# A change to a kernel

A Trainium2 kernel in raw Bass. Each change is traced through the code before it is run; then its result is given, and at the end why.

## The inputs

From the reference program:

~~~python
D_MODEL = 1024
BATCH = 1
SEQ = 256
DEPTH = 2
N_MIXERS = 2
N_SELF_HEADS = 12
N_MEM_HEADS = 4
HEAD_DIM = 64
SELF_WIDTH = N_SELF_HEADS * HEAD_DIM
MEM_WIDTH = N_MEM_HEADS * HEAD_DIM
MIX_WIDTH = SELF_WIDTH + MEM_WIDTH
N_MEM = 256
D_FF = -(-8 * D_MODEL // (3 * 256)) * 256
FOX_Q_BLOCK = 128
MOBA_BLOCK = 256
MOBA_TOPK = 3
MOBA_Q_CHUNK = 32
N_FOX_LAYERS = (DEPTH + 1) // 2
N_MOBA_LAYERS = DEPTH // 2
FOX_PROJ = 3 * SELF_WIDTH + N_SELF_HEADS + MEM_WIDTH
MOBA_PROJ = 3 * SELF_WIDTH + MEM_WIDTH
NEG = -1e30
RMS_EPS = 1e-6
DEPTH_2 = 1
CHUNK = 64
Q_BLOCK = 128
EPS = 1e-6
MLA_HEADS = 8
QK_NOPE = 64
QK_ROPE = 32
QK_HEAD = QK_NOPE + QK_ROPE
V_HEAD = 64
Q_LORA = 256
KV_LORA = 128
ROPE_THETA = 10000.0
LRU_WIDTH = 1024
LRU_BLOCKS = 8
LRU_BW = LRU_WIDTH // LRU_BLOCKS
CONV_WIDTH = 4
LRU_C = 8.0
PEER_HEADS = 8
N_KEYS = 128
N_EXPERTS = N_KEYS * N_KEYS
PEER_DKEY = 256
PEER_HALF = PEER_DKEY // 2
PEER_TOPK = 16
TOKEN_BLOCK = 128
_drawn_inputs = setup_inputs
def setup_inputs(seed=0):
    out = dict(first_inputs(seed))
    for name, value in second_inputs(seed + 1).items():
        if name != "x":
            out[name + "_2"] = value
    return out
def setup_inputs(seed=0):
    import zlib
    import numpy as np
    out = dict(_drawn_inputs(seed))
    spreads = {}
    factors = {'norm_mix': 3.374,
     'norm_mem': 8.0,
     'b_ada_2': 2.693,
     'norm1_g_2': 8.0,
     'q_a_norm_g_2': 8.0,
     'kv_a_norm_g_2': 8.0,
     'q_norm_g_2': 8.0,
     'k_norm_g_2': 8.0,
     'conv_b_2': 5.206,
     'b_rg_2': 30.474,
     'b_ig_2': 21.498,
     'norm2_g_2': 44.634}
    for name, (base, spread) in spreads.items():
        noise = np.random.default_rng([zlib.crc32(name.encode()), seed]).standard_normal(out[name].shape)
        drawn = base * np.exp(spread * noise) if base else spread * noise
        out[name] = __import__('jax').numpy.asarray(drawn.astype(out[name].dtype))
    for name, factor in factors.items():
        out[name] = (out[name] * factor).astype(out[name].dtype)
    return out
~~~

## The kernel

This version passes the check below. Parts that the changes do not touch are left out, as marked.

~~~python
from contextlib import ExitStack
import numpy as np
import concourse.bass as bass
from concourse import mybir
P = 128
T = 256
NB = T // P
D = 1024
KC = D // P
FF = 2816
NF = FF // P
HEADS = 12
ITEMS = 32
DH = 64
QKH = 96
# ... lines 16 to 39 left out
LAYER_TILES = [21, 20]
PAIRS = 4
# ... lines 42 to 59 left out
    for layer in range(2):
        at, gate = LAYER_AT[layer], 1 - layer
# ... lines 62 to 85 left out
    steps, at = [], 0
# ... lines 87 to 95 left out
LAT_AT = sum(LAYER_TILES) + 2 * PAIRS + 2 * (KC + 3 * NF)
LX_AT = LAT_AT + 3
# ... lines 98 to 113 left out
COLS = {}
# ... lines 115 to 119 left out
    COLS[_name] = _at
    _at += _n
N_COLS = _at
CONST = {}
_at = 0
for _name, _n in (("ident", P), ("ones", T), ("causal", T), ("chunked", T), ("dist", T),
# ... lines 126 to 129 left out
def two_blocks(nc, wstream, x_t, mem_t, cols, const, head_gains, c_rows, positions, w_krope, w_uq, w_ukv,
               w_rg, w_ig, sub_keys, w_ada, expert_u, expert_v, out):
    with ExitStack() as ctx:
        def sb(name, shape, dt=F32):
            return ctx.enter_context(nc.sbuf_tensor(name, shape, dt))
        def beneath(name, shape):
            with nc.sbuf_tensor(name, shape, F32R) as t:
                return [t[:, a] for a in range(shape[1])]
        def sem(name):
            return ctx.enter_context(nc.semaphore(name))
        ring = sb("ring", [P, RING * D])
        X = sb("X", [P, KC, T])
        X2L, = beneath("x2_lo", [P, 1, KC, T])
        XN = sb("XN", [P, KC, T])
        rope_split, = beneath("rope_split", [P, 1, 2, KC, ROPE])
        WKRH, WKRL = rope_split[:, 0], rope_split[:, 1]
        WKR = rope_split
        MEM = sb("MEM", [P, KC, T])
        RECH, = beneath("rec_hi", [P, 1, KC, T])
        SQ = sb("SQ", [P, KC, T])
        attn_split, = beneath("attn_split", [P, 1, 4, KC, T])
# ... lines 151 to 156 stand in the diff
        V = attn[:, 6144:8192].rearrange("p (b e) -> p b e", b=NB)
        HT = attn[:, 2048:4096].rearrange("p (c t) -> p c t", c=KC)
        HH = MEMH
        early_splits = beneath("early_splits", [P, 2, 2 * D])
        late_f32r, = beneath("late_f32r", [P, 1, 4, KC, T])
# ... lines 162 to 166 left out
        XH, XL = beneath("x_split", [P, 2, KC, T])
# ... lines 168 to 171 left out
        X2H, = beneath("x2_hi", [P, 1, KC, T])
        ada = sb("ada", [P, 2 * D])
        ada_parts = [ada[:, 0:D], ada[:, D:2 * D], late[:, 5120:6144]]
        FH, FL = beneath("product_split", [P, 2, 2, T])
# ... lines 176 to 190 left out
        col = sb("col", [P, N_COLS])
        gains = sb("gains", [P, 2, QKH])
        cs = late[:, 4096:5120]
        pos_i = sb("pos_i", [P, NB], I32)
# ... lines 195 to 197 left out
        HL, = beneath("heads_lo", [P, 1, KC, T])
        wrg = sb("wrg", [P, KC, P])
        wig = sb("wig", [P, KC, P])
        key_split, = beneath("key_split", [P, 1, 2 * D])
        subk = sb("subk", [P, 16, NKEYS])
        RS = sb("RS", [P, T])
        RM = sb("RM", [P, T])
        mod = sb("mod", [P, 48])
# ... lines 206 to 208 left out
        gs1 = sb("gs1", [P, 8])
        gs2 = sb("gs2", [P, 8])
# ... lines 211 to 214 left out
        MG = [latw[:, c * T:(c + 1) * T] for c in range(10)]
        MG += [w[:, 2 * c:2 * c + 2, :].rearrange("p c t -> p (c t)") for w in (wrg, wig) for c in range(4)][:6]
        Y = attn[:, 4096:6144].rearrange("p (c t) -> p c t", c=KC)
        DG = soft[:, 0:2 * T]
# ... lines 219 to 224 stand in the diff
        hs8 = sb("hs8", [P, 4, 16])
        spl = sb("spl", [P, 5, 8])
        QQ = [(ada if j < 8 else latw)[:, (j % 8) * T:(j % 8 + 1) * T] for j in range(16)]
        S = mid[:, 0:4096]
# ... lines 229 to 232 left out
        XNAT = ring[:, 0:2048].rearrange("p (b d) -> p b d", b=NB)
# ... lines 234 to 238 left out
        tk = SQ[:, :, :].rearrange("p c t -> p (c t)")
# ... lines 240 to 252 left out
        ones = con[:, CONST["ones"]:CONST["ones"] + T]
# ... lines 254 to 260 left out
        PS = ctx.enter_context(nc.psum_tensor("PS", [P, 8, 512], F32))
        H2N = [PS[:, 4 + 2 * b:6 + 2 * b, :].rearrange("p a e -> p (a e)") for b in range(NB)]
        unit_landed = [sem(f"unit_landed{s}") for s in range(RING)]
        units_begun = sem("units_begun")
        hi_ready = sem("hi_ready")
        split_begun = sem("split_begun")
        mh_ready, ml_ready = sem("mh_ready"), sem("ml_ready")
        xh_ready, xl_ready = sem("xh_ready"), sem("xl_ready")
# ... lines 269 to 275 left out
        ada_used = sem("ada_used")
        x_updated = sem("x_updated")
        tile_for = {"act": sem("tile_for_act"), "vec": sem("tile_for_vec"), "res": sem("tile_for_residual"),
                    "std": sem("sum_for_std")}
        took = {"act": sem("act_took"), "vec": sem("vec_took"), "res": x_updated, "std": sem("std_ready")}
        residual_squared, summed = sem("residual_squared"), sem("summed")
        squared, normed, mem_normed = sem("squared"), sem("normed"), sem("mem_normed")
        vec_step, act_step = sem("vec_step"), sem("act_step")
# ... lines 284 to 288 left out
        sums_set, pair_sums, root, mean_ready, diag_set, spread, rs_copied = (
            sem("sums_set"), sem("pair_sums"), sem("root"), sem("mean_ready"), sem("diag_set"), sem("spread"), sem("rs_copied"))
# ... lines 291 to 294 left out
        query_made, query_scaled = sem("query_made"), sem("query_scaled")
        krope_set, qk_squared = sem("krope_set"), sem("qk_squared")
        gate_scaled, up_scaled = sem("gate_scaled"), sem("up_scaled")
        gate_ready, up_ready, silu_done, ff_ready, down_done = (
# ... lines 299 to 304 stand in the diff
            sem("conv_ready"), sem("decay_ready"), sem("one_m_ready"), sem("root_ready"), sem("rec_ready"))
        y_ready, g2diag = sem("y_ready"), sem("g2diag")
        idx_ready, best_ready, gexp_ready, prob_ready, dot_ready, gelu_ready, w_ready = (
# ... lines 308 to 319 left out
            def due(s, k=1):
                awaited[s.name] = awaited.get(s.name, 0) + k
                return awaited[s.name]
            def one(s, k=1):
                made[s.name] = made.get(s.name, 0) + k
                return 1
            def own(s):
                return made[s.name]
# ... lines 328 to 338 left out
        def hi_of(u):
            return split_of(u)[:, 0:D]
        def lo_of(u):
            return split_of(u)[:, D:2 * D]
# ... lines 343 to 367 left out
        def _(sp):
# ... lines 369 to 376 left out
            for layer in range(2):
                at = LAYER_AT[layer]
                for u in range(at, at + PROJ_UNITS[layer]):
# ... lines 380 to 385 left out
                    if u >= RING:
                        sp.wait_ge(units_begun, u - RING + 1)
                    load(u, order[u])
                at += PROJ_UNITS[layer]
                with sp.Fori(0, 3 * NF // RING) as i:
                    for m in range(RING):
                        sp.wait_ge(units_begun, i * RING + (at + m - RING + 1))
# ... lines 393 to 461 left out
        def _(pe):
            due, one, own = counts()
            free = {}
            made = {"act": 0, "vec": 0, "res": 0, "std": 0}
            unit = [0]
            def begin(bank):
                if bank in free:
                    pe.wait_ge(*free[bank])
            def handed(bank, by):
                made[by] += 1
                free[bank] = (took[by], made[by])
                return 1
# ... lines 474 to 505 left out
            def proj(bank, u, x, waits=(None, None)):
                begin(bank)
                mm = split_T(PS[:, bank, 0:T], u, None, x[0], x[1], *waits)
                mm.then_inc(tile_for["act"], handed(bank, "act"))
# ... lines 510 to 539 left out
            def keep_busy(times, bank=6):
                for _ in range(times):
                    pe.matmul(PS[:, bank, 0:T], ident, ones, start=True, stop=True)
# ... lines 543 to 614 left out
            def first_block(layer):
# ... lines 616 to 675 left out
                for c in range(HELD + 1):
                    mm = out_part(bank["wo", c], out_at + c, PAIR_ORDER[7 if c < HELD else EARLY:], last=True, signal=c > 0)
                    mm.then_inc(tile_for["res"], handed(bank["wo", c], "res"))
                for c in range(HELD + 1, KC):
# ... lines 680 to 682 left out
                    mm.then_inc(tile_for["res"], handed(bank["wo", c], "res"))
            def feed_forward(layer):
# ... lines 685 to 700 left out
                def down(f, par, u, i, first=False, last=False):
                    pe.wait_ge(fh_ready, f + (base + 1))
                    pe.wait_ge(fl_ready, f + (base + 1))
                    pe.wait_ge(hi_ready, u + 1 if i is None else i * RING + (u + 1))
                    pe.wait_ge(units_begun, u + 1 if i is None else i * RING + (u + 1))
                    for o in range(KC):
                        out_o = PS[:, 4 + o // 2, (o % 2) * T:(o % 2 + 1) * T]
                        whi, wlo = (w[:, o * P:(o + 1) * P] for w in (hi_of(u), lo_of(u)))
                        mm = pe.matmul(out_o, whi, FH[:, par, :], start=first and o % 2 == 0, stop=False,
                                       skip_group_check=True)
                        if o == 0:
                            mm.then_inc(split_begun, 1)
# ... lines 713 to 720 left out
                for by in made:
                    pe.wait_ge(took[by], made[by])
# ... lines 723 to 735 left out
                for bank in range(4):
                    free[bank] = (ff_ready, base + NF)
# ... lines 738 to 744 left out
            norm_sum(0, SQ, KC, units=start_units)
            start_busy(2)
            norm_sum(3, XN, KC, units=start_units)
            start_busy(4)
            for layer in range(2):
# ... lines 750 to 779 stand in the diff
                for b in range(NB):
                    at = 2 * b * ROPE
                    pe.matmul(PS[:, ROPE_BANK, at:at + 2 * ROPE].rearrange("p (s e) -> p s e", s=2),
                              X2H[:, c, b * P:(b + 1) * P], WKR[:, :, c, :],
                              start=b == 0 and c == 0, stop=False, skip_group_check=True)
                    mm = pe.matmul(PS[:, ROPE_BANK, at:at + ROPE], X2L[:, c, b * P:(b + 1) * P], WKRH[:, c, :],
                                   start=False, stop=c == KC - 1, skip_group_check=True)
                if c == KC - 1:
                    mm.then_inc(tile_for["act"], handed(ROPE_BANK, "act"))
                if c == 3:
                    pe.wait_ge(squared, due(squared, 3))
                    norm_sum(4, SQ, 2, k=0)
                    norm_sum(5, SQ[:, 2:3, :], 1, k=0)
            pe.wait_ge(lora_normed, due(lora_normed, 3))
            pe.wait_ge(latent_loaded, 16 * 4)
            for b in range(NB):
                for g in range(2):
                    at = bank["uq", 2 * b + g]
                    begin(at)
                    for k in range(2):
                        mm = pe.matmul(PS[:, at, 0:384], HT[:, 3 + k, b * P:(b + 1) * P],
                                       wuq[:, k, g * 384:(g + 1) * 384], start=(k == 0), stop=(k == 1))
                    mm.then_inc(tile_for["act"], handed(at, "act"))
            for b in range(NB):
                for g in range(2):
# ... lines 805 to 808 left out
                    mm.then_inc(tile_for["act"], handed(at, "act"))
            for c in range(KC):
                proj(bank["gate", c], GATE2_AT + c, x2)
            for c in range(KC):
# ... lines 813 to 817 left out
                mm.then_inc(tile_for["act"], handed(at, "act"))
# ... lines 819 to 832 left out
            for j in range(4):
                u = WA_AT + j
                for o in range(2):
                    at = bank["wa", 2 * j + o]
                    begin(at)
                    if o == 0:
                        pe.wait_ge(hi_ready, u + 1)
                        pe.wait_ge(units_begun, u + 1)
                    for q, (w, low) in enumerate(((hi_of(u), 0), (lo_of(u), 0), (hi_of(u), 4))):
                        for k in range(4):
                            mm = pe.matmul(PS[:, at, 0:T], w[:, (4 * o + k) * P:(4 * o + k + 1) * P], MEMH[:, low + k, :],
                                           start=q == 0 and k == 0, stop=q == 2 and k == 3)
                            if o == 0 and q == 0 and k == 0:
                                mm.then_inc(split_begun, 1)
                    mm.then_inc(tile_for["vec"], handed(at, "vec"))
            for c in range(KC):
# ... lines 849 to 851 left out
                mm.then_inc(tile_for["vec"], handed(at, "vec"))
            for c in range(KC):
# ... lines 854 to 856 left out
                mm.then_inc(tile_for["res"], handed(at, "res"))
            unit[0] = SPLIT_UNITS
            due(normed, 5 * KC)
            def key_scores(h, bank, blocks=range(NB)):
# ... lines 861 to 866 left out
                mm.then_inc(tile_for["act"], handed(bank, "act"))
# ... lines 868 to 979 left out
        def _(act):
# ... lines 981 to 985 left out
            def squares(src, chunks=KC, updated=None, dst=SQ):
                for c in range(chunks):
                    if updated is not None:
                        act.wait_ge(updated, due(updated))
                    act.activation(dst[:, c, :], src[:, c, :], ACT.Square).then_inc(squared, 1)
# ... lines 991 to 995 left out
            def split_hi(u, i=None):
                if u >= SPLIT_UNITS:
                    return
                v = 16 * (u // RING + 1)
                act.wait_ge(unit_landed[u % RING], v if i is None else i * 16 + v)
                if u >= SPLITS and not fills_wait(u):
                    act.wait_ge(split_begun, u - 1 if i is None else i * RING + (u - 1))
                act.activation(hi_of(u), raw(u), ACT.Copy).then_inc(hi_ready, 1)
# ... lines 1004 to 1007 left out
            def take(dst, src, func=ACT.Copy, **kw):
                act.wait_ge(tile_for["act"], due(tile_for["act"]))
                act.activation(dst, src, func, **kw).then_inc(took["act"], one(took["act"]))
# ... lines 1011 to 1043 left out
            def first_block(layer):
# ... lines 1045 to 1101 left out
                for c in range(KC):
                    if c < KC - 2:
                        split_hi(out_at + HELD + 1 + c)
                    act.wait_ge(x_updated, due(x_updated))
                    act.activation(XH[:, c, :], X[:, c, :], ACT.Copy, scale=colv(f"norm_ffn{layer}", c)).then_inc(xh_ready, 1)
                    act.activation(SQ[:, c, :], X[:, c, :], ACT.Square).then_inc(residual_squared, 1)
                split_hi(LAYER_AT[layer] + PROJ_UNITS[layer] + 2)
                std(7, D)
            def feed_forward(layer):
# ... lines 1111 to 1118 left out
                def product_hi(f, par, waits):
# ... lines 1120 to 1122 left out
                    act.activation(FH[:, par, :], FA[:, par, :], ACT.Copy).then_inc(fh_ready, 1)
                u = LAYER_AT[layer] + PROJ_UNITS[layer]
                if layer:
                    act.activation(WKRH, wkr[:, :, :], ACT.Copy).then_inc(rope_hi, 1)
# ... lines 1127 to 1150 left out
                for f in (NF - 2, NF - 1):
                    silu(f, f % 2)
                    split_hi(u)
# ... lines 1154 to 1157 left out
                    split_hi(u + 1)
                    split_hi(u + 2)
# ... lines 1160 to 1162 left out
            squares(MEM)
            std(0, D, RM)
            act.wait_ge(x_loaded, 16)
            squares(X, dst=XN)
            split_hi(0)
            std(3, D)
            chunks_hi(MEMH, MN, mem_normed, mh_ready)
            split_hi(1)
            act.wait_ge(cols_loaded, 16)
            for layer in range(2):
                if layer:
                    squares(X, updated=x_updated)
# ... lines 1175 to 1197 stand in the diff
                split_hi(LX_AT + c + 2)
                act.wait_ge(tile_for["act"], due(tile_for["act"]))
                act.activation(XC[:, c, :], PS[:, bank["lx", c], 0:T], ACT.Identity, scale=colv("conv_w", 24 + c),
                               bias=colv("conv_b", c))
                act.activation(LX[:, c, 3:3 + T], PS[:, bank["lx", c], 0:T], ACT.Copy).then_inc(took["act"], one(took["act"]))
# ... lines 1203 to 1207 left out
                if c == 3:
                    std(4, 2 * P)
                    std(5, P, RM)
            take(KR[:, :, :, :], PS[:, ROPE_BANK, 0:2 * NB * ROPE].rearrange("p (b s e) -> p b s e", b=NB, s=2))
            for b in range(NB):
                for g in range(2):
                    take(QKN[:, b, g * 384:(g + 1) * 384], PS[:, bank["uq", 2 * b + g], 0:384])
            for b in range(NB):
                for g in range(2):
                    src = PS[:, bank["ukv", 2 * b + g], 0:512].rearrange("p (h e) -> p h e", h=4)
                    act.wait_ge(tile_for["act"], due(tile_for["act"]))
                    act.activation(QKN[:, 2 + b, g * 384:(g + 1) * 384].rearrange("p (h e) -> p h e", h=4)[:, :, 0:NOPE],
                                   src[:, :, 0:NOPE], ACT.Copy)
                    act.activation(V[:, b, g * T:(g + 1) * T].rearrange("p (h e) -> p h e", h=4),
                                            src[:, :, NOPE:P], ACT.Copy).then_inc(took["act"], one(took["act"]))
            act.wait_ge(took["act"], own(took["act"]))
            act.activation(soft[:, 0:768], QKN[:, 0, :], ACT.Square).then_inc(qk_squared, 1)
            for c in range(KC):
                split_hi(GATE2_AT + c + 2)
                take(LG[:, c, :], PS[:, bank["gate", c], 0:T], ACT.Gelu_apprx_tanh)
                if c < 3:
                    if c:
                        act.wait_ge(krope_set, c)
                    act.activation(soft[:, (c + 1) * 768:(c + 2) * 768], QKN[:, c + 1, :], ACT.Square).then_inc(qk_squared, 1)
                if c == 5:
                    for q in range(4):
                        act.wait_ge(hsq_ready, due(hsq_ready))
                        act.activation(hs8[:, q, 8:16], hs8[:, q, 0:8], ACT.Sqrt, bias=EPS,
                                       scale=1.0 / QKH).then_inc(hstd_ready, 1)
            for c in range(KC):
                act.wait_ge(tile_for["act"], due(tile_for["act"]))
                act.activation(SQ[:, c, :], PS[:, bank["lru", c], 0:T], ACT.Sigmoid, bias=colv("b_rg", c))
                act.activation(MEM[:, c, :], PS[:, bank["lru", c], T:2 * T], ACT.Sigmoid,
                               bias=colv("b_ig", c)).then_inc(took["act"], one(took["act"]))
            act.wait_ge(took["act"], own(took["act"]))
            act.wait_ge(sp_ready, due(sp_ready))
            def decays(chunks):
                for c in chunks:
                    act.activation(TH[:, c, :], SQ[:, c, :], ACT.Tanh, scale=spl[:, 2, c:c + 1])
                    act.activation(SQ[:, c, :], SQ[:, c, :], ACT.Exp,
                                   scale=spl[:, 3, c:c + 1]).then_inc(decay_ready, one(decay_ready))
            before, earlier, earliest = None, None, None
            for c in range(16):
# ... lines 1251 to 1267 left out
                if c >= 9:
                    act.wait_ge(rec_ready, due(rec_ready))
                    act.activation(RECH[:, c - 9, :], XC[:, c - 9, :], ACT.Copy).then_inc(rech_ready, 1)
# ... lines 1271 to 1273 left out
            act.activation(RECH[:, KC - 1, :], XC[:, KC - 1, :], ACT.Copy).then_inc(rech_ready, 1)
            for j in range(4):
                split_hi(WA_AT + j + 2)
            for c in range(KC):
                split_hi(WL_AT + c + 2)
                act.wait_ge(y_ready, due(y_ready))
                act.activation(YH[:, c, :], Y[:, c, :], ACT.Copy).then_inc(yh_ready, 1)
            early_table(ACT.Sqrt)
            split_hi(WO2_AT + 2)
            for c in range(KC):
                if c < KC - 1:
                    split_hi(WO2_AT + c + 3)
                act.wait_ge(x_updated, due(x_updated))
                act.activation(SQ[:, c, :], X[:, c, :], ACT.Square).then_inc(residual_squared, 1)
                act.activation(XU[:, c, :, 0:P], X[:, c, :].rearrange("p (b t) -> p b t", b=NB), ACT.Copy,
                               scale=gs2[:, c:c + 1]).then_inc(gained, 1)
# ... lines 1290 to 1312 left out
            def shift_query(j, cols, at):
                act.wait_ge(query_scaled, at)
                act.activation(QQ[j][:, cols], QQ[j][:, cols], ACT.Identity,
                               bias=query_shift[:, j:j + 1]).then_inc(took["act"], one(took["act"]))
# ... lines 1317 to 1354 left out
        def _(ve):
# ... lines 1356 to 1371 left out
            def split_lo(u, i=None):
                if u >= SPLIT_UNITS:
                    return
                ve.wait_ge(hi_ready, u + 1 if i is None else i * RING + (u + 1))
                ve.tensor_tensor(lo_of(u), raw(u), hi_of(u).bitcast(F32), ALU.subtract).then_inc(units_begun, 1)
# ... lines 1377 to 1381 left out
            def gain(name):
                return col[:, COLS[name]:COLS[name] + 8]
# ... lines 1384 to 1418 left out
            def group_low(layer, g):
                pair, b = groups[layer][g]
                ve.wait_ge(heads_ready, group_base[layer] + g + 1)
                ve.tensor_tensor(low_heads(layer, pair)[:, b * P:(b + 1) * P], PS[:, 7, 0:P],
                                 HH[:, pair, b * P:(b + 1) * P].bitcast(F32), ALU.subtract).then_inc(heads_lo, 1)
            def first_block(layer):
# ... lines 1425 to 1436 left out
                for s, (kind, c, _) in enumerate(FUSED[:-KC]):
                    if layer == 0 and s == 0:
# ... lines 1439 to 1441 left out
                        ve.scalar_tensor_tensor(spl[:, 0, :], spl[:, 4, :], 2.0, lam, ALU.mult, ALU.add).then_inc(vec_step, one(vec_step))
                        ve.wait_ge(vec_step, own(vec_step))
                        ve.tensor_scalar(spl[:, 0, :], spl[:, 0, :], 0.0, None, ALU.max).then_inc(lam_ready, one(lam_ready))
                    if layer == 0 and s == 1:
                        ve.wait_ge(const_loaded, 16)
                        ve.wait_ge(fgate_logs, due(fgate_logs))
                        ve.scalar_tensor_tensor(FY[:], FY[:], 0.0, FG[:], ALU.min, ALU.subtract).then_inc(vec_step, one(vec_step))
                        ve.wait_ge(vec_step, own(vec_step))
                        ve.tensor_tensor_scan(FT[:], ones, FY[:], 0.0, ALU.mult, ALU.add).then_inc(fcum_ready, one(fcum_ready))
                        ve.wait_ge(sp_ln, due(sp_ln))
                        ve.tensor_tensor(spl[:, 1, :], spl[:, 1, :], spl[:, 4, :], ALU.add).then_inc(vec_step, one(vec_step))
# ... lines 1453 to 1457 left out
                    if layer == 0 and (kind, c) == ("v", 1):
                        ve.wait_ge(tile_for["vec"], due(tile_for["vec"]))
                        ve.tensor_copy(FQ[:], PS[:, FQ_BANK, 0:T]).then_inc(took["vec"], one(took["vec"]))
                        ve.wait_ge(took["vec"], own(took["vec"]))
# ... lines 1462 to 1490 left out
                def gained_lo(c):
                    ve.wait_ge(xh_ready, due(xh_ready))
                    ve.scalar_tensor_tensor(XL[:, c, :], X[:, c, :], colv(f"norm_ffn{layer}", c), XH[:, c, :].bitcast(F32),
                                            ALU.mult, ALU.subtract).then_inc(xl_ready, one(xl_ready))
                for c in range(KC):
                    ve.wait_ge(tile_for["res"], due(tile_for["res"]))
                    ve.tensor_tensor(X[:, c, :], X[:, c, :], PS[:, bank["wo", c], 0:T], ALU.add).then_inc(x_updated, one(x_updated))
                    if c:
                        gained_lo(c - 1)
# ... lines 1500 to 1502 left out
                gained_lo(KC - 1)
                add_square(KC - 1)
                split_lo(out_at + HELD + KC - 2)
            def ada_sum(landings, step, j, s):
                w = ada_parts[s]
                ve.wait_ge(ada_landed[s], landings)
                ve.tensor_tensor_reduce(w, w, cs, 1.0, 0.0, ALU.mult, ALU.add,
# ... lines 1510 to 1515 stand in the diff
                    ve.wait_ge(gate_ready, f + (base + 1))
                    ve.tensor_tensor(GS[:, f, :], PS[:, ff_bank(layer, 0, f), 0:T], RS[:], ALU.mult).then_inc(gate_scaled, 1)
                def early_product(f):
                    ve.wait_ge(up_ready, f + (base + 1))
                    ve.tensor_tensor(US[:, f, :], PS[:, ff_bank(layer, 1, f), 0:T], RS[:], ALU.mult).then_inc(up_scaled, 1)
# ... lines 1521 to 1530 left out
                def product_lo(f, par, waits):
# ... lines 1532 to 1534 left out
                    ve.tensor_tensor(FL[:, par, :], FA[:, par, :], FH[:, par, :].bitcast(F32),
                                     ALU.subtract).then_inc(fl_ready, 1)
# ... lines 1537 to 1571 left out
                else:
# ... lines 1573 to 1581 left out
                    ve.tensor_tensor(WKRL, wkr[:, :, :], WKRH.bitcast(F32), ALU.subtract).then_inc(rope_lo, 1)
                    ve.memset(two_sums[:, :, 0], 1.0)
                    ve.tensor_tensor(two_sums[:, :, 1], gain("norm_final"), gain("norm_final"), ALU.mult).then_inc(sums_set, 1)
                    with ve.Fori((48 - ADA_FF0) // ADA_SLOTS, loops) as i:
                        for m in range(2):
# ... lines 1587 to 1592 stand in the diff
                    product_lo(f, f % 2, True)
                    split_lo(u + 1)
                    if f == NF - 2:
                        split_lo(u + 2)
                    if layer == 0:
                        half = KC // 2 * (f % 2)
                        chunks_lo(MEML, MN, MEMH, mh_ready, ml_ready, range(half, half + KC // 2))
# ... lines 1600 to 1605 stand in the diff
                    else:
# ... lines 1607 to 1613 stand in the diff
                if b == 0 and q == 0:
                    ve.tensor_copy(hs8[:, 0, 0:NB], pos_i[:, :]).then_inc(vec_step, one(vec_step))
                    ve.wait_ge(vec_step, own(vec_step))
                shift = float(np.float32(np.pi / 2)) if q else 0.0
                ve.tensor_scalar(ang[:, b, q * 16:q * 16 + 16], freq, hs8[:, 0, b:b + 1], None, ALU.mult).then_inc(vec_step, one(vec_step))
                ve.wait_ge(vec_step, own(vec_step))
                ve.tensor_scalar(ang[:, 6 + b, q * 16:q * 16 + 16], ang[:, b, q * 16:q * 16 + 16],
                                      float(np.float32(1 / (2 * np.pi))), 0.25 * q, ALU.mult, ALU.add).then_inc(vec_step, one(vec_step))
                ve.wait_ge(vec_step, own(vec_step))
                for v in (12582912.0, -12582912.0):
                    ve.tensor_scalar(ang[:, 6 + b, q * 16:q * 16 + 16], ang[:, 6 + b, q * 16:q * 16 + 16],
                                          v, None, ALU.add).then_inc(vec_step, one(vec_step))
# ... lines 1626 to 1632 left out
                for part in (p1, p2, p3):
                    dst = ang[:, 2 + b, q * 16:q * 16 + 16]
                    ve.scalar_tensor_tensor(dst, turns, -part, src, ALU.mult, ALU.add).then_inc(vec_step, one(vec_step))
                    ve.wait_ge(vec_step, own(vec_step))
                    src = dst
                if q:
                    ve.tensor_scalar(dst, dst, shift, None, ALU.add).then_inc(vec_step, one(vec_step))
# ... lines 1640 to 1647 left out
            def conv(chunks):
                for c in chunks:
                    ve.wait_ge(took["act"], LX_TAKEN + c + 1)
# ... lines 1651 to 1658 left out
            def head_norms(s):
                ve.wait_ge(qk_squared, s + 1)
                sq = soft[:, s * 768:(s + 1) * 768]
                ve.tensor_reduce(hs8[:, s, 0:8], sq.rearrange("p (h e) -> p h e", h=MH), AXX, ALU.add).then_inc(hsq_ready, one(hsq_ready))
            def head_scale(s):
# ... lines 1664 to 1686 left out
                ve.tensor_tensor(t1, w[0], w[1], ALU.subtract).then_inc(vec_step, one(vec_step))
                ve.tensor_tensor(t2, w[2], w[3], ALU.add).then_inc(qk_normed, one(qk_normed))
# ... lines 1689 to 1692 left out
            invert_rms(RM)
            scale_norm(MN, MEM, gain("norm_mem0"), RM, mem_normed)
# ... lines 1695 to 1698 left out
            split_lo(2)
            scale_norm(XN, X, gain("norm_mix0"), RS, normed)
            split_lo(3)
            for layer in range(2):
# ... lines 1703 to 1716 stand in the diff
            ve.tensor_tensor(roots[:, 2, :], roots[:, 1, :], roots[:, 1, :], ALU.mult).then_inc(vec_step, one(vec_step))
            ve.wait_ge(vec_step, own(vec_step))
            ve.tensor_tensor(roots[:, 2, :], roots[:, 2, :], PS[:, 3, 0:2 * NB].rearrange("p (b j) -> p b j", b=NB)[:, :, 1],
                             ALU.mult).then_inc(mean_ready, 1)
            ve.wait_ge(root, 2)
            ve.reciprocal(roots[:, 4, :], roots[:, 3, :]).then_inc(vec_step, one(vec_step))
            ve.wait_ge(vec_step, own(vec_step))
            ve.tensor_tensor(roots[:, 5, :], roots[:, 4, :], roots[:, 1, :], ALU.mult).then_inc(vec_step, one(vec_step))
            ve.wait_ge(vec_step, own(vec_step))
            for q, r in ((0, 5), (1, 1)):
# ... lines 1727 to 1744 stand in the diff
                if c == 3:
                    split_lo(LX_AT + 2)
            for c in range(KC):
                ve.memset(LX[:, c, 0:3], 0.0).then_inc(vec_step, one(vec_step))
            ve.wait_ge(vec_step, own(vec_step))
            for c in range(1, KC):
                split_lo(LX_AT + c + 2)
                if c == 4:
                    invert_rms()
                    for k in range(2):
                        ve.scalar_tensor_tensor(HT[:, 3 + k, :], HT[:, k, :], colv("q_a", k), RS[:],
                                                ALU.mult, ALU.mult).then_inc(lora_normed, one(lora_normed))
                    invert_rms(RM)
                    ve.scalar_tensor_tensor(HT[:, 5, :], HT[:, 2, :], colv("kv_a"), RM[:],
# ... lines 1759 to 1762 left out
            for c in range(KC):
                split_lo(GATE2_AT + c + 2)
                if c == 0:
                    ve.wait_ge(took["act"], LATENT_TAKEN)
                    for b in range(NB):
                        ve.tensor_tensor(QKN[:, 2 + b, :].rearrange("p (h e) -> p h e", h=MH)[:, :, NOPE:QKH],
                                         KR[:, b, 0, :].unsqueeze(1).to_broadcast([P, MH, ROPE]),
                                         KR[:, b, 1, :].unsqueeze(1).to_broadcast([P, MH, ROPE]),
                                         ALU.add).then_inc(krope_set, one(krope_set))
# ... lines 1772 to 1783 left out
            def recurrence_lo(chunks):
                for q in chunks:
                    ve.wait_ge(rech_ready, due(rech_ready))
                    ve.tensor_tensor(RECL[:, q, :], XC[:, q, :], RECH[:, q, :].bitcast(F32), ALU.subtract).then_inc(recl_ready, 1)
            before, earlier, earliest = None, None, None
            for c in range(16):
# ... lines 1790 to 1799 left out
                if c == 1:
                    ve.wait_ge(took["act"], RGIG_TAKEN)
                if 1 <= c <= 4:
# ... lines 1803 to 1806 left out
                    ve.tensor_tensor(XC[:, q, :], SQ[:, q, :], SQ[:, q, :], ALU.mult).then_inc(vec_step, one(vec_step))
                    ve.wait_ge(vec_step, own(vec_step))
                    ve.scalar_tensor_tensor(TH[:, q, :], XC[:, q, :], 1.0, TH[:, q, :], ALU.add, ALU.mult).then_inc(
# ... lines 1810 to 1812 left out
                if c >= 8:
# ... lines 1814 to 1816 left out
                    ve.tensor_tensor_scan(TH[:, q, :], SQ[:, q, :], MEM[:, q, :], 0.0, ALU.mult, ALU.add).then_inc(vec_step, one(vec_step))
# ... lines 1818 to 1824 left out
            for j in range(4):
# ... lines 1826 to 1828 left out
                for q in range(2 * j, 2 * j + 2):
                    ve.wait_ge(tile_for["vec"], due(tile_for["vec"]))
                    ve.scalar_tensor_tensor(Y[:, q, :], MG[q], 1.0, PS[:, bank["wa", q], 0:T],
                                            ALU.add, ALU.mult).then_inc(took["vec"], one(took["vec"]))
# ... lines 1833 to 2046 left out
    for layer in range(2):
# ... lines 2048 to 2128 left out
~~~

## The check

Each version is built for the chip and then run in the instruction-level simulator with its race detector on. The run must end, and the outputs must be finite and agree with the reference within bounds. A version can fail by a data race, a semaphore race, a deadlock, NaN or inf, wrong values, a read of memory that it has not written, or a refusal by the build. The simulator fills memory that was never written with NaN and refuses most reads of bytes that still belong to an earlier tile.

## Change 1, to the kernel above

~~~diff
--- before.py
+++ after.py
@@ -151,6 +151,9 @@
         YL, YH = attn_split[:, 2], attn_split[:, 3]
         wide_splits = attn_split[:, 0].rearrange("p c t -> p (c t)")
         MEML, MEMH = beneath("mem_split", [P, 2, KC, T])
+        xg_split, = beneath("xg_split", [P, 1, 4 * KC * T])
+        XGH = xg_split[:, 4096:4096 + KC * (T + 2)].rearrange("p (c t) -> p c t", c=KC)
+        XGL = attn_split[:, 0]
         attn = sb("attn", [P, 4 * KC * T])
         QT = attn[:, 0:2048].rearrange("p (c t) -> p c t", c=KC)
         KT = attn[:, 4096:6144].rearrange("p (c t) -> p c t", c=KC)
@@ -219,6 +222,7 @@
         two_sums = sb("two_sums", [P, KC, 2])
         roots = sb("roots", [P, 6, NB])
         gsf = sb("gsf", [P, 8])
+        lat_shift = sb("lat_shift", [P, 4])
         query_shift = sb("query_shift", [P, 6])
         KR = sb("KR", [P, NB, 2, ROPE])
         ang = sb("ang", [P, 8, 32])
@@ -299,6 +303,8 @@
             sem("gate_ready"), sem("up_ready"), sem("silu_done"), sem("ff_ready"), sem("down_done"))
         c_ready, angle_ready, trig_ready = sem("c_ready"), sem("angle_ready"), sem("trig_ready")
         lora_normed = sem("lora_normed")
+        gsf_set, shift2_set = sem("gsf_set"), sem("shift2_set")
+        lat_made, lat_scaled = sem("lat_made"), sem("lat_scaled")
         hsq_ready, hstd_ready, qk_normed = sem("hsq_ready"), sem("hstd_ready"), sem("qk_normed")
         lam_ready, sp_exp, sp_ln, sp_ready = sem("lam_ready"), sem("sp_exp"), sem("sp_ln"), sem("sp_ready")
         conv_ready, decay_ready, one_m_ready, root_ready, rec_ready = (
@@ -750,30 +756,56 @@
                 first_block(layer)
                 feed_forward(layer)
             bank = banks[2]
-            begin(3)
-            pe.wait_ge(sums_set, 1)
+            def pair_part(chunks):
+                for c in chunks:
+                    pe.wait_ge(squared, due(squared))
+                    for b in range(NB):
+                        mm = pe.matmul(PS[:, 3, 2 * b:2 * b + 2], SQ[:, c, b * P:(b + 1) * P], two_sums[:, c, :],
+                                       start=c == 0 and b == 0, stop=c == KC - 1, skip_group_check=True)
+                return mm
+            def spread_row(a):
+                pe.wait_ge(diag_set, a + 1)
+                pe.matmul(PS[:, 4 + a, 0:T], ones[:, 0:P], DG[:, a * T:(a + 1) * T], start=True, stop=True).then_inc(spread, 1)
+            def latent(c):
+                at, u = bank["lat", c], LAT_AT + c
+                begin(at)
+                pe.wait_ge(hi_ready, u + 1)
+                if c == 0:
+                    pe.wait_ge(shift2_set, 1)
+                for k in range(KC):
+                    if c == 0:
+                        pe.wait_ge(xh_ready, due(xh_ready))
+                    mm = pe.matmul(PS[:, at, 0:T + 2], hi_of(u)[:, k * P:(k + 1) * P], XGH[:, k, :], start=k == 0, stop=False,
+                                   skip_group_check=True)
+                    if k == 0:
+                        mm.then_inc(split_begun, 1)
+                if c == 0:
+                    begin(3)
+                    pe.wait_ge(sums_set, 1)
+                    pair_part(range(0, 4))
+                pe.wait_ge(units_begun, u + 1)
+                for k in range(KC):
+                    pe.matmul(PS[:, at, 0:T + 2], lo_of(u)[:, k * P:(k + 1) * P], XGH[:, k, :], start=False, stop=k == KC - 1,
+                              skip_group_check=True)
+                if c == 0:
+                    pair_part(range(4, KC)).then_inc(pair_sums, 1)
+                for k in range(KC):
+                    if c == 0:
+                        pe.wait_ge(xl_ready, due(xl_ready))
+                    mm = pe.matmul(PS[:, at, 0:T], hi_of(u)[:, k * P:(k + 1) * P], XGL[:, k, :], start=False, stop=k == KC - 1,
+                                   skip_group_check=True)
+                mm.then_inc(lat_made, handed(at, "act"))
+            latent(0)
+            latent(1)
+            spread_row(0)
+            latent(2)
+            spread_row(1)
+            free[3] = (diag_set, 2)
+            free[4] = (normed, 5 * KC)
+            free[5] = (rs_copied, 2)
+            x2 = (X2H, X2L)
             for c in range(KC):
-                pe.wait_ge(squared, due(squared))
-                for b in range(NB):
-                    mm = pe.matmul(PS[:, 3, 2 * b:2 * b + 2], SQ[:, c, b * P:(b + 1) * P], two_sums[:, c, :],
-                                   start=c == 0 and b == 0, stop=c == KC - 1, skip_group_check=True)
-            mm.then_inc(pair_sums, 1)
-            keep_busy(2)
-            for a in range(2):
-                pe.wait_ge(diag_set, a + 1)
-                begin(2 - a)
-                pe.matmul(PS[:, 2 - a, 0:T], ones[:, 0:P], DG[:, 0:T] if a == 0 else DG[:, T:2 * T],
-                          start=True, stop=True).then_inc(spread, 1)
-            free[3] = (diag_set, 2)
-            free[2] = (normed, 5 * KC)
-            free[1] = (rs_copied, 1)
-            keep_busy(2)
-            x2 = (X2H, X2L)
-            proj(bank["lat", 0], LAT_AT, x2, (xh_ready, xl_ready))
-            for c in range(1, 3):
-                proj(bank["lat", c], LAT_AT + c, x2)
-            for c in range(KC):
-                proj(bank["lx", c], LX_AT + c, x2)
+                proj(bank["lx", c], LX_AT + c, x2, (xh_ready, xl_ready) if c == 0 else (None, None))
                 if c == 0:
                     pe.wait_ge(rope_hi, 1)
                     pe.wait_ge(rope_lo, 1)
@@ -1175,23 +1207,31 @@
                 first_block(layer)
                 feed_forward(layer)
             bank = banks[2]
-            squares(X, updated=x_updated)
+            act.wait_ge(gsf_set, 1)
+            for c in range(KC):
+                act.wait_ge(x_updated, due(x_updated))
+                act.activation(XGH[:, c, 0:T], X[:, c, :], ACT.Copy, scale=gsf[:, c:c + 1]).then_inc(xh_ready, 1)
+                act.activation(SQ[:, c, :], X[:, c, :], ACT.Square).then_inc(squared, 1)
             early_table(ACT.Sqrt)
+            split_hi(LAT_AT + 2)
             act.wait_ge(pair_sums, 1)
             act.activation(roots[:, 0, :], PS[:, 3, 0:2 * NB].rearrange("p (b j) -> p b j", b=NB)[:, :, 0], ACT.Sqrt,
                            bias=EPS, scale=1.0 / D).then_inc(root, 1)
             act.wait_ge(mean_ready, 1)
             act.activation(roots[:, 3, :], roots[:, 2, :], ACT.Sqrt, bias=EPS, scale=1.0 / D).then_inc(root, 1)
+            split_hi(LAT_AT + 3)
+            act.wait_ge(spread, 1)
+            act.activation(RM[:], PS[:, 4, 0:T], ACT.Copy).then_inc(rs_copied, 1)
             for c in range(KC):
                 act.wait_ge(normed, due(normed))
                 act.activation(X2H[:, c, :], XN[:, c, :], ACT.Identity, bias=mod[:, c:c + 1]).then_inc(xh_ready, 1)
-            split_hi(LAT_AT + 2)
+            split_hi(LAT_AT + 4)
             act.wait_ge(spread, 2)
-            act.activation(RS[:], PS[:, 1, 0:T], ACT.Copy).then_inc(rs_copied, 1)
+            act.activation(RS[:], PS[:, 5, 0:T], ACT.Copy).then_inc(rs_copied, 1)
             for c in range(3):
-                if c:
-                    split_hi(LAT_AT + c + 2)
-                take(HT[:, c, :], PS[:, bank["lat", c], 0:T])
+                act.wait_ge(lat_scaled, c + 1)
+                act.activation(HT[:, c, :], HT[:, c, :], ACT.Identity, bias=lat_shift[:, c:c + 1]).then_inc(
+                    took["act"], one(took["act"]))
             act.wait_ge(took["act"], own(took["act"]))
             squares(HT, chunks=3)
             for c in range(KC):
@@ -1510,6 +1550,15 @@
                                         adat[:, s:s + 1]).then_inc(vec_step, 1)
                 ve.wait_ge(vec_step, step)
                 ve.tensor_copy(mod[:, bass.ds(j, 1)], adat[:, s:s + 1]).then_inc(ada_used, 1)
+            def modulation():
+                ve.wait_ge(ada_used, 48)
+                ve.tensor_tensor(mod[:], mod[:], col[:, COLS["b_ada"]:COLS["b_ada"] + 48], ALU.add).then_inc(vec_step, one(vec_step))
+                ve.wait_ge(vec_step, own(vec_step))
+                ve.scalar_tensor_tensor(gs1[:], mod[:, 8:16], 1.0, gain("norm1"), ALU.add, ALU.mult).then_inc(vec_step, one(vec_step))
+                ve.scalar_tensor_tensor(gs2[:], mod[:, 32:40], 1.0, gain("norm2"), ALU.add, ALU.mult).then_inc(vec_step, one(vec_step))
+                ve.tensor_scalar(mod[:, 16:24], mod[:, 16:24], 0.5, None, ALU.mult).then_inc(vec_step, one(vec_step))
+                ve.wait_ge(vec_step, own(vec_step) - 2)
+                ve.tensor_tensor(gsf[:], gs1[:], gain("norm_final"), ALU.mult).then_inc(gsf_set, 1)
             def feed_forward(layer):
                 base = NF * layer
                 def scale_gate(f):
@@ -1587,6 +1636,8 @@
                             looped(u, i, m)
                             split_lo(u + 3 * m + 2, i)
                 u += 3 * (NF - 4)
+                if layer:
+                    modulation()
                 for f in (NF - 2, NF - 1):
                     split_lo(u)
                     product(f, f % 2)
@@ -1600,6 +1651,15 @@
                     u += 3
                 if layer == 0:
                     split_lo(u - 1)
+                def gained_lo(c):
+                    ve.wait_ge(xh_ready, due(xh_ready))
+                    ve.scalar_tensor_tensor(XGL[:, c, :], X[:, c, :], gsf[:, c:c + 1], XGH[:, c, 0:T].bitcast(F32),
+                                            ALU.mult, ALU.subtract).then_inc(xl_ready, one(xl_ready))
+                if layer:
+                    ve.tensor_copy(XGH[:, :, T], mod[:, 0:8]).then_inc(vec_step, one(vec_step))
+                    ve.wait_ge(vec_step, own(vec_step))
+                    ve.tensor_tensor(XGH[:, :, T + 1], mod[:, 0:8], XGH[:, :, T].bitcast(F32), ALU.subtract).then_inc(shift2_set, 1)
+                    ve.wait_ge(gsf_set, 1)
                 for c in range(KC):
                     if c < KC - 2:
                         ve.wait_ge(down_part, (KC // 2 - 1) * layer + c // 2 + 1)
@@ -1607,7 +1667,10 @@
                         ve.wait_ge(down_done, base + NF)
                     ve.tensor_tensor(X[:, c, :], X[:, c, :], PS[:, 4 + c // 2, (c % 2) * T:(c % 2 + 1) * T],
                                               ALU.add).then_inc(x_updated, one(x_updated))
+                    if layer and c:
+                        gained_lo(c - 1)
                 if layer:
+                    gained_lo(KC - 1)
                     split_lo(u - 1)
                 ve.wait_ge(x_updated, own(x_updated))
             def trig(b, q):
@@ -1703,14 +1766,6 @@
                 first_block(layer)
                 feed_forward(layer)
             bank = banks[2]
-            ve.wait_ge(ada_used, 48)
-            ve.tensor_tensor(mod[:], mod[:], col[:, COLS["b_ada"]:COLS["b_ada"] + 48], ALU.add).then_inc(vec_step, one(vec_step))
-            ve.wait_ge(vec_step, own(vec_step))
-            ve.scalar_tensor_tensor(gs1[:], mod[:, 8:16], 1.0, gain("norm1"), ALU.add, ALU.mult).then_inc(vec_step, one(vec_step))
-            ve.scalar_tensor_tensor(gs2[:], mod[:, 32:40], 1.0, gain("norm2"), ALU.add, ALU.mult).then_inc(vec_step, one(vec_step))
-            ve.tensor_scalar(mod[:, 16:24], mod[:, 16:24], 0.5, None, ALU.mult).then_inc(vec_step, one(vec_step))
-            ve.wait_ge(vec_step, own(vec_step) - 2)
-            ve.tensor_tensor(gsf[:], gs1[:], gain("norm_final"), ALU.mult).then_inc(vec_step, one(vec_step))
             ve.wait_ge(root, 1)
             ve.reciprocal(roots[:, 1, :], roots[:, 0, :]).then_inc(vec_step, one(vec_step))
             ve.wait_ge(vec_step, own(vec_step))
@@ -1727,18 +1782,30 @@
                 for b in range(NB):
                     ins = ve.tensor_scalar(DG[:, q * T + b * P:q * T + (b + 1) * P], ident, roots[:, r, b:b + 1], None, ALU.mult)
                 ins.then_inc(diag_set, 1)
+            def scale_latent(c):
+                at = bank["lat", c]
+                ve.wait_ge(lat_made, c + 1)
+                ve.wait_ge(rs_copied, 1)
+                ve.tensor_copy(lat_shift[:, 3:4], PS[:, at, T:T + 1]).then_inc(vec_step, one(vec_step))
+                ve.tensor_tensor(HT[:, c, :], PS[:, at, 0:T], RM[:], ALU.mult).then_inc(vec_step, one(vec_step))
+                ve.wait_ge(vec_step, own(vec_step) - 1)
+                ve.tensor_tensor(lat_shift[:, c:c + 1], lat_shift[:, 3:4], PS[:, at, T + 1:T + 2], ALU.add).then_inc(lat_scaled, 1)
+            split_lo(LAT_AT + 2)
             ve.wait_ge(spread, 1)
             for c in range(KC):
-                ve.scalar_tensor_tensor(XN[:, c, :], X[:, c, :], gsf[:, c:c + 1], PS[:, 2, 0:T],
+                ve.scalar_tensor_tensor(XN[:, c, :], X[:, c, :], gsf[:, c:c + 1], PS[:, 4, 0:T],
                                         ALU.mult, ALU.mult).then_inc(normed, one(normed))
-            split_lo(LAT_AT + 2)
+            scale_latent(0)
+            split_lo(LAT_AT + 3)
             for c in range(KC):
                 ve.wait_ge(xh_ready, due(xh_ready))
                 ve.scalar_tensor_tensor(X2L[:, c, :], XN[:, c, :], mod[:, c:c + 1], X2H[:, c, :].bitcast(F32),
                                         ALU.add, ALU.subtract).then_inc(xl_ready, one(xl_ready))
-            split_lo(LAT_AT + 3)
+                if c == 2:
+                    scale_latent(1)
+            scale_latent(2)
             split_lo(LAT_AT + 4)
-            ve.wait_ge(rs_copied, 1)
+            ve.wait_ge(rs_copied, 2)
             for c in range(KC):
                 ve.scalar_tensor_tensor(X[:, c, :], X[:, c, :], col[:, COLS["norm_final"] + c:COLS["norm_final"] + c + 1], RS[:],
                                         ALU.mult, ALU.mult).then_inc(vec_step, one(vec_step))
~~~

### Trace

1. Hunks in order.
 - Memory: `xg_split` (8192 columns, F32R) is laid beneath `attn`. `XGH` takes columns 4096..6159 and `XGL = attn_split[:, 0]`, columns 0..2047.
 - `lat_shift` is [P, 4].
 - Semaphores: `gsf_set`, `shift2_set`, `lat_made`, `lat_scaled`.
 - PE: the `lat` products are taken from the unnormalised x (258 columns). The pair sums in bank 3 are interleaved. The spread rows move from banks 2, 1 to 4, 5. `lx` 0 takes the xh/xl waits, and `keep_busy` goes.
 - ACT: writes `XGH` and `SQ`, copies bank 4 to `RM` and bank 5 to `RS`, and adds a bias on `HT`.
 - VE helpers: `modulation()` moves before the last two f of layer 1. `gained_lo`, the shift columns and `scale_latent` are new.
 - VE main: `XN` reads bank 4, and the wait for `RS` becomes `rs_copied` 2.

2. Space. `xg_split` is 32 KiB, released at once, and `attn = sb(...)` of 4*8*256 = 8192 floats takes the same place. Net growth is the 16 bytes of `lat_shift` and some padding.
 `XGH` ends at 4096 + 8*258 = 6160, inside 8192. It spills 16 columns into `V` (6144..). `V` is next written by ACT at the `ukv` takes, after PE has finished all latent reads, because those takes follow `tile_for` of later matmuls. Closed.

3. Do the new names overlap one another? `XGL` is 0..2047, `HT` chunks 0..2 are 2048..2815, and `XGH` is 4096..6159. They are disjoint.
 `wide_splits` is also `attn_split[:, 0]`. Which units use it is in the left-out `split_of`. Layer 0's feed-forward tail writes `MEML` to the same 0..2047, so that tail at least does not hold weights there. For LAT units the deciding lines are left out.
 `GS`, `US` and `FA` are also placed in left-out lines.

4. `modulation()` early: are all 48 columns summed? It waits `ada_used` 48. VE's own loop covers `(48 - ADA_FF0) // ADA_SLOTS` trips before it, and neither the printed loop tail nor the last two f sum more. The wait follows the Fori, so it can be met.
 `mod` is written, `vec_step` is waited, and `gs1`, `gs2` and the 0.5 follow. `own - 2` covers `gs1`, and `gsf` increments `gsf_set`. The later `own(vec_step)` wait after the shift copy covers `gs2` and the scale.

5. Shift columns. `XGH[:, :, T]` takes the rounded `mod[:, 0:8]`, `vec_step` is waited, then `T + 1` takes the remainder and raises `shift2_set` 1. PE waits `shift2_set` 1 before reading 258 columns. The producers write F32R tiles, so the operand is rounded. 258 columns is under 512, one bank.

6. Algebra. The accumulator holds whi·XGH + wlo·XGH + whi·XGL in columns 0..255, where XG = x·gsf. Columns 256 and 257 hold W·shift_hi and W·shift_lo, with both weight halves.
 `HT` = PS·`RM`, then the bias is `lat_shift` = column 256 + column 257. The old input was x·gsf·row + shift. `RM` is a copy of bank 4, the a = 0 row that formerly multiplied `XN` from bank 2. The results are equal.

7. Accumulation flags. `start=k == 0` only in the first pass clears the bank and sets bits for all 258 columns. The later passes add. The third pass leaves 256 and 257 alone, and they are complete after pass two. The pair sums interleave in bank 3. A `first_mm` clears only its own bank (the Trainium skill, PSUM page), so neither disturbs the other provided `bank["lat", 0]` is not 3. The `banks` table is left out.

8. Counts. xh: ACT adds 8 for `XGH` and 8 for `X2H`. VE awaits 8 in `gained_lo` and 8 in the X2L loop. PE awaits 8 in `latent(0)` and 8 in `lx` 0. xl: VE adds 8 + 8, PE awaits 8 + 8. `squared`: 8 made, 4 + 4 awaited.
 `tile_for["act"]` loses three increments on PE and three `take`s on ACT. `took["act"]` still gains three, matching `handed`, so `LX_TAKEN` keeps its value.

9. Progress.
 - VE updates X 0, ACT writes `XGH` 0, VE updates X 1, then `gained_lo(0)`. `XGH` 7 needs only x_updated 8, issued before `gained_lo(6)`.
 - `latent(0)` needs hi and lo of LAT_AT, both made before the X updates. Its k = 0 matmul raises `split_begun`, which frees ACT's `split_hi(LAT_AT + 2)`.
 - The pair sums give root 1, mean, root 2, diag 1 and 2.
 - `latent(1)` needs `split_lo(u - 1)`, issued before the reciprocals. Its start frees `split_hi(LAT_AT + 3)`.
 - `spread_row(0)`, then `latent(2)` with `split_lo(LAT_AT + 2)`, which VE issues before waiting for spread.
 - `split_hi(LAT_AT + 4)` needs `latent(2)` begun, which does not need ACT's `X2H`.
 - `scale_latent(1)` at c == 2 needs `lat_made` 2. `scale_latent(2)` needs 3. Both are independent of VE by then. No cycle.

10. `scale_latent` reads. One PSUM input per instruction: a copy of column T, then PS·`RM`, then SBUF + PS column T + 1. This respects the rule of the Trainium skill (PSUM page) on two PSUM inputs.
 `own - 1` covers the copy, the only value read back. `lat_scaled` sits on the third instruction, while ACT reads `HT` from the second. The Trainium skill calls the VectorE queue strict FIFO. The DG rows likewise signal only on their last instruction. The Trainium skill warns against taking the DRAIN as a fence for a dependent read. Here ACT waits for a still later instruction that itself stood behind a `vec_step` wait, so the exposure is small.

11. `RM` lifetime. ACT writes it after spread 1, and VE reads it after `rs_copied` 1, the last read before `lat_scaled` 3. ACT's next write is `std(5, P, RM)`, after its `lat_scaled` 3 wait. Closed.

12. Banks 4 and 5. The spread writes come after `diag_set`, which VE issues after all its X updates from banks 4..7. The next PE use of 4 waits `normed` 5*KC for VE. ACT's `RM` read precedes its `X2H` increments, which `lx` 0 awaits. Bank 5 is freed by `rs_copied` 2, the ACT copy itself.

13. Do two engines touch bank 4 at once? ACT: `act.wait_ge(spread, 1)`, then `act.activation(RM[:], PS[:, 4, 0:T]`. VE: `ve.wait_ge(spread, 1)`, then eight reads of `PS[:, 4, 0:T]`. Nothing orders ACT's read against these. The old code kept them in banks 1 and 2.
 Both are reads, so no byte is changed. On silicon the Trainium skill (PSUM page) says read against read in one bank and quadrant raises a collision, so this is a real hazard there. Whether the simulator's detector counts two reads as a conflict is not shown. By bytes alone there is no race.

14. Weighing. Counts, order and algebra close. The riskiest new access is the pair of unordered reads of bank 4, harmless in bytes but a bank conflict if reads are counted. Next come the unseen placement of `XGL` against `wide_splits` and of `lat` in the bank table. The more probable outcome is a pass, with a reported bank conflict as the chief alternative.

Verdict before the run: it passes the check (chance of passing: 62 in 100).

### Result

The version failed with a data race.

~~~text
PsumBankConflict: PSUM bank conflict (core 0): Activation READ(PS) and the earlier DVE READ(PS) both use PSUM bank 4, partitions 0-31, and nothing orders them: the earlier instruction is DVE instruction #893 and engine Activation is only synchronized with DVE instructions through #882.
Prior Instruction I-13677 : DVE TensorScalarPtr out=[dt.float32@XN_set+1792:[[2048, 128], [1, 256]]] in=[dt.float32@X_set+1792:[[2048, 128], [1, 256]], dt.float32@gsf_set+7:[[8, 128], [1, 1]], dt.float32@PS_set+2048:[[4096, 128], [1, 256]]] op0=AluOpType.mult reverse0=False op1=AluOpType.mult reverse1=False apply_transpose=False is_tensor_scalar_addr=False is_scalar_tensor_tensor=True is_tensor_tensor_scan=False negate_second_output=False  update:S[normed]++1
Current Instruction I-9930 : ACT Activation wait:S[spread]>=1 out=[dt.float32@RM_set:[[256, 128], [1, 256]]] in=[dt.float32@PS_set+2048:[[4096, 128], [1, 256]], 0, 1, 0] func=ActivationFunctionType.Copy  update:S[rs_copied]++1
~~~

## Trying a fix

Step 13 found this pair: DVE #893, the eighth `XN` product, and I-9930, ACT's `RM` copy, both read bank 4 behind `spread` 1. ACT knows DVE only through #882. A repair must order copy before products; waiting on `rs_copied` 1 does, without delaying `RM`.

~~~diff
--- before.py
+++ after.py
@@ -1792,5 +1792,5 @@
                 ve.tensor_tensor(lat_shift[:, c:c + 1], lat_shift[:, 3:4], PS[:, at, T + 1:T + 2], ALU.add).then_inc(lat_scaled, 1)
             split_lo(LAT_AT + 2)
-            ve.wait_ge(spread, 1)
+            ve.wait_ge(rs_copied, 1)
             for c in range(KC):
                 ve.scalar_tensor_tensor(XN[:, c, :], X[:, c, :], gsf[:, c:c + 1], PS[:, 4, 0:T],
~~~

ACT raises `rs_copied` after its bank 4 read, so all eight VE reads follow it, and `free[4]` through `normed` now covers both readers. ACT's copy needs only `latent(1)`, diag row 0 and unit LAT_AT + 3, none behind the new wait, so no cycle forms. The second increment follows `normed`, hence follows the wait. The left-out bank table, `split_of` and values never compared remain the risk. Chance of passing: 82 in 100.

The patched version failed with a data race.

~~~text
RaceCondition: Single-core race (core 0)
WRITE(lat_shift) without proper synchronization with prior op READ(lat_shift) which is DVE instruction #896, but this WRITE is only synchronized with DVE instructions through #894.
Prior Instruction I-13683 : DVE TensorTensor wait:S[vec_step]>=135 out=[dt.float32@lat_shift_set:[[4, 128], [1, 1]]] in=[dt.float32@lat_shift_set+3:[[4, 128], [1, 1]], dt.float32@PS_set+257:[[4096, 128], [1, 1]]] op=AluOpType.add  update:S[lat_scaled]++1
Current Instruction I-13694 : DVE TensorCopy wait:S[rs_copied]>=1 out=[dt.float32@lat_shift_set+3:[[4, 128], [1, 1]]] in=[dt.float32@PS_set+768:[[4096, 128], [1, 1]]]  update:S[vec_step]++1
~~~

### A second try, on top of the first

The bank 4 report is gone; a second fault that the crash there hid now shows. DVE #896, I-13683, is the last line of one `scale_latent` call: it reads `lat_shift[:, 3:4]`, the operand at `lat_shift_set+3`, and raises `lat_scaled`. I-13694 is the copy of the next call, which writes that same column. Within a call, `own(vec_step) - 1` covers only the copy, #894, so #896 itself is never awaited: the next copy waits for `lat_made` and for `rs_copied` 1, which is long met. The change set this off by giving all three calls one scratch column. A repair has to order each copy after the previous add, or give each call a column. Waiting for `lat_scaled` at c does the first without new space, and it serves both later calls.

~~~diff
--- before.py
+++ after.py
@@ -1786,4 +1786,6 @@
                 at = bank["lat", c]
                 ve.wait_ge(lat_made, c + 1)
+                if c:
+                    ve.wait_ge(lat_scaled, c)
                 ve.wait_ge(rs_copied, 1)
                 ve.tensor_copy(lat_shift[:, 3:4], PS[:, at, T:T + 1]).then_inc(vec_step, one(vec_step))
~~~

Call c waits for exactly the c increments that earlier calls raise on the same engine, so the scratch read precedes its overwrite and no cycle can arise. Later `lat_scaled` increments are VE's own, issued after the wait. Each column c of `lat_shift` is written once, and `HT` is read by ACT behind `lat_scaled`. What could still fail lies later: overlays of `XGH` placed in left-out lines, bank reuse by `lx`, or the output values. Chance of passing: 80 in 100.

The patched version passed the check.

The pass confirms both orders together; the second wait was never run without the first, and nothing was run on a chip. The patch cures both faults and gives up the overlap of ACT's copy with the products. Two corrections: a repair need not "order copy before products", since ordering the products before the copy, or giving the two readers separate banks, would also remove the conflict; #896 is not "never awaited", since ACT waits for `lat_scaled`, and what was missing is a wait in front of the next copy. The `rs_copied` wait inside `scale_latent` is now redundant.

## Why change 1 failed

Two engines may not use one PSUM bank and quadrant unordered, reads included; the first message and the Trainium skill's page "PSUM — Partial Sum Buffer" both give this. Before the change DVE alone read row 0, in bank 2, and ACT copied the other row from bank 1.

The second rule: in the check, a VectorE instruction that overwrites, without reading it, a value that an earlier VectorE instruction read needs a wait or an explicit drain that covers that reader, though both are on the same engine. The scratch column did not exist before the change.

A chip would be exposed to the first fault as well. That page reports an error status and mostly wrong data for colliding ScalarE and VectorE reads. Both engines start from the same event, so overlap is likely. The second fault is shown by the check alone: both instructions are on one in-order queue, no run shows a chip going wrong there, and the second wait may do no more than satisfy the check. Not run on a chip.

The trace in hindsight. Step 13 found the exact pair and quoted the collision rule, then closed with "By bytes alone there is no race", and step 14 called the reads "harmless in bytes". The assumption was that the detector might ignore two reads. The cited page counts reads against reads, and the check runs with the race detector on, so the unordered pair was the strongest ground for forecasting a failure.

Step 13's "The old code kept them in banks 1 and 2" also blurs the cause. It speaks as if two reads of one row had been kept apart, while the copy of row 0 into `RM` is a new second reader of that row.

Step 10 checked that the copy is finished before its value is read back, but not that the read is finished before the next call overwrites the column. That was the second fault.

Step 14's "Counts, order and algebra close" is therefore false for the order: neither the two reads of bank 4 nor the reuse of the scratch column was ordered.

Step 10 also reasons that the exposure of the `HT` write is small because the third instruction "stood behind a `vec_step` wait". That wait, `own(vec_step) - 1`, covers the copy only, so it adds nothing for `HT`. The patched version keeps those signals, and no run reports a fault there.

To carry over. When a change gives a PSUM bank and quadrant a user on another engine, reader or writer, look for waits that order the two accesses, directly or through other engines. Reads by two engines of one bank and quadrant are already a conflict when both are released by the same semaphore value and nothing else orders them. When a helper reuses a scratch column from call to call, look also for a wait that covers the last read before the next write, even on one engine.
